# A change to a kernel

A Trainium2 kernel in raw Bass. Each change is traced through the code before it is run; then its result is given, and at the end why.

## The inputs

From the reference program:

~~~python
D_MODEL = 1024
BATCH = 1
SEQ = 256
DEPTH = 1
GRID_W = 64
D_MIX = D_MODEL
HEAD_DIM = 64
N_Q_HEADS = 8
N_KV_HEADS = 2
GQA_GROUP = N_Q_HEADS // N_KV_HEADS
ATTN_W = N_Q_HEADS * HEAD_DIM
KV_W = N_KV_HEADS * HEAD_DIM
LRU_W = D_MIX - ATTN_W
LRU_BLOCKS = 8
LRU_BW = LRU_W // LRU_BLOCKS
LRU_C = 8.0
CONV_W = 4
CONV_PAD_L = 2
ROPE_THETA = 10000.0
ROPE_HALF = HEAD_DIM // 2
Q_BLOCK = 128
N_EXPERTS = 32
TOP_K = 4
D_FF = D_MODEL
SWIGLU_ALPHA = 1.702
SWIGLU_LIMIT = 7.0
MOE_BLOCK = 256
NORM_EPS = 1e-5
IN_W = ATTN_W + 2 * KV_W + 2 * LRU_W
DEPTH_2 = 2
MEM_LEN = 256
N_EVEN = (DEPTH_2 + 1) // 2
N_ODD = DEPTH_2 // 2
EPS = 1e-6
A_HEADS = 4
A_WIDTH = D_MODEL // 2
HEAD_DIM_2 = A_WIDTH // A_HEADS
IDX_HEADS = 16
IDX_DIM = 64
TOPK_MAX = 256
ROPE_THETA_2 = 500000.0
POOL_WINDOWS = (2, 4, 8, 16)
B_WIDTH = D_MODEL - A_WIDTH
POOL_GROUP = B_WIDTH // len(POOL_WINDOWS)
AB_SIZES = (A_WIDTH, A_WIDTH, A_WIDTH, B_WIDTH, IDX_HEADS * IDX_DIM, IDX_HEADS, IDX_DIM)
C_HEADS = 4
def setup_inputs(seed=0):
    out = dict(first_inputs(seed))
    for name, value in second_inputs(seed + 1).items():
        if name != "x":
            out[name + "_2"] = value
    return out
def setup_inputs(seed=0):
    import zlib
    import numpy as np
    out = dict(_drawn_inputs(seed))
    spreads = {}
    factors = {'b_gate': 7.039,
     'b_up': 8.0,
     'b_down': 6.932,
     'norm_cross_2': 8.0,
     'norm_mem_2': 5.876,
     'a_q_norm_2': 8.0,
     'a_k_norm_2': 8.0,
     'conv_b_in_2': 5.544,
     'conv_dw_b_2': 3.117,
     'conv_ln_b_2': 6.406,
     'cross_q_norm_2': 8.0,
     'cross_k_norm_2': 8.0}
    for name, (base, spread) in spreads.items():
        noise = np.random.default_rng([zlib.crc32(name.encode()), seed]).standard_normal(out[name].shape)
        drawn = base * np.exp(spread * noise) if base else spread * noise
        out[name] = __import__('jax').numpy.asarray(drawn.astype(out[name].dtype))
    for name, factor in factors.items():
        out[name] = (out[name] * factor).astype(out[name].dtype)
    return out
~~~

## The kernel

This version passes the check below. Parts that the changes do not touch are left out, as marked.

~~~python
from contextlib import ExitStack
import numpy as np
import concourse.bass as bass
from concourse import mybir
F32 = mybir.dt.float32
I32 = mybir.dt.int32
ALU = mybir.AluOpType
ACT = mybir.ActivationFunctionType
AX = mybir.AxisListType.X
P = 128
T = 256
D = 1024
C = D // P
UNIT = 2048
RING = 12
E = 32
NARROW = 64
WIDE = 128
BLOCKS = T // WIDE
# ... lines 20 to 31 left out
AT = {}
# ... lines 33 to 73 left out
class Chain:
    def __init__(self, eng, sem, offset=0):
        self.eng, self.sem, self.offset, self.n = eng, sem, offset, 0
    def mark(self, ins):
        ins.then_inc(self.sem, 1)
        self.n += 1
# ... lines 80 to 84 left out
def build(nc, x, mem, stream, vecs, tables, moe_b, b_down, w_router, b_router, mem_kv, out):
    with ExitStack() as ctx:
# ... lines 87 to 94 left out
        B = sb("B", [P, 12560])
# ... lines 96 to 116 left out
        PS = [ctx.enter_context(nc.psum_tensor(f"bank{i}", [P, 512], F32)) for i in range(8)]
        def V(name, i=0, n=1):
            return vec[:, VAT[name] + i:VAT[name] + i + n]
        def tb(name):
            return tab[:, TAT[name]:TAT[name] + dict(TABLES)[name]]
        def reg(a, *shape, rows=P):
            n = int(np.prod(shape))
            v = B[0:rows, a:a + n]
            if len(shape) == 2:
                return v.rearrange("p (a b) -> p a b", a=shape[0])
            if len(shape) == 3:
                return v.rearrange("p (a b c) -> p a b c", a=shape[0], b=shape[1])
            return v
# ... lines 130 to 146 left out
        xtok = reg(0, 2, D)
        xs = reg(2048, C, WIDE)
        hT = [reg(3072 + 512 * w, 4, WIDE) for w in range(2)]
# ... lines 150 to 154 left out
        yS = reg(6656, D)
# ... lines 156 to 163 left out
        cnt = reg(8150, 2)
        GT = reg(8192, T, rows=E)
        bd = reg(8448, D, rows=E)
        sel = reg(9472, 2, WIDE)
# ... lines 168 to 173 stand in the diff
        dqk = reg(2592, 8, T)
        dv = reg(4640, 2, 512)
        up = reg(5664, 4, 272)
        w1 = reg(6752, 4, 272)
# ... lines 178 to 184 left out
        cvt = [reg(6144, 2, D), reg(10240, 2, D)]
# ... lines 186 to 202 left out
        diag = reg(7000, NDIAG, P)
        GATE_BANKS = (4, 5, 6, 7, 0, 1, 4, 5)
        hstd = [std[:, :], prob[:, 0, :, :].rearrange("p b t -> p (b t)"), prob[:, 1, 0, :]]
        landed = [sem(f"landed{s}") for s in range(RING)]
# ... lines 207 to 216 stand in the diff
            msq_ready mstat_mm mstd_ready memn_ready ck_raw cksq_ready kstd_ready krec_ready kb_mm kn_ready
            cv_ready k_spilled v_spilled kv_back cq_raw cqsq_ready cqstat_mm cqstd_ready
# ... lines 219 to 225 stand in the diff
        ROUND = ("", "2")
        block = ctx.enter_context(nc.Block())
        @block.sync
        def _(sp):
            for dst, src in ((vec, vecs), (xT, x)):
                sp.dma_start(dst[:], src).then_inc(S["x_loaded"], 16)
            sp.dma_start(tab[:, TAT["ident"]:TAT["ones"] + P], tables[:, TAT["ident"]:TAT["ones"] + P])\
                .then_inc(S["x_loaded"], 16)
            for u in range(HELD):
                if u == 2:
                    for lo, hi in ((0, TAT["ident"]), (TAT["ones"] + P, NT)):
# ... lines 237 to 242 left out
            for u in range(HELD, EARLY + RING):
                if slot_of(u) == HELD:
                    sp.wait_ge(S["k_spilled"], 32)
                    sp.wait_ge(S["v_spilled"], 32)
                    sp.wait_ge(S["units_done"], EARLY)
                elif slot_of(u) < HELD:
                    sp.wait_ge(S["units_done"], u - HELD + 1)
                sp.dma_start(ring[:, slot_of(u), :], stream[u]).then_inc(landed[slot_of(u)], 16)
            turns = (N_UNITS - EARLY) // RING
            with sp.Fori(1, turns) as i:
                for s in range(RING):
                    sp.wait_ge(S["units_done"], i * RING + (EARLY + s - RING + 1))
                    sp.dma_start(ring[:, s, :], stream[i * RING + (EARLY + s)]).then_inc(landed[s], 16)
            for u in range(EARLY + turns * RING, N_UNITS):
                sp.wait_ge(S["units_done"], u - RING + 1)
# ... lines 258 to 263 left out
        def _(pool):
# ... lines 265 to 274 left out
            pool.dma_start(mem_kv[3], ring[:, HELD + 2, :]).then_inc(S["v_spilled"], 16)
            pool.wait_ge(S["res_ready"], 4)
            pool.dma_start(bd[:, :], b_down).then_inc(S["bd_loaded"], 16)
            pool.memset(G[:, :, E:E + 1], 0.0).then_inc(S["pads_ready"], 1)
# ... lines 279 to 284 stand in the diff
            pool.wait_ge(S["o_ready"], 12)
            pool.dma_start(ckn[0][:, :, :], mem_kv[0].rearrange("p (a t) -> p a t", a=8)).then_inc(S["kv_back"], 16)
            pool.dma_start(cvt[0][:, :, :], mem_kv[1].rearrange("p (a t) -> p a t", a=2)).then_inc(S["kv_back"], 16)
            pool.wait_ge(S["res_ready"], 4 * 3)
# ... lines 289 to 293 left out
        def _(pe):
# ... lines 295 to 298 left out
            def stationary(u, dst, rhs, ready=None):
# ... lines 300 to 306 left out
                mm.then_inc(S["units_done"], 1)
# ... lines 308 to 372 left out
            for n in range(8):
                if n == 3:
                    pe.wait_ge(S["mstd_ready"], 1)
                if n >= 6:
                    pe.wait_ge(S["lru_ev"], n - 5)
# ... lines 378 to 380 left out
                mm.then_inc(S["lru_mm"] if n < 7 else S["units_done"], 1)
            for j in range(2):
                pe.wait_ge(S["qsq_ready"], j + 1)
                pe.wait_ge(S["lru_ev"], j + 3)
# ... lines 385 to 389 left out
            for j in range(2):
                pe.wait_ge(S["lru_ev"], j + 5)
# ... lines 392 to 394 left out
            pe.wait_ge(S["lru_ev"], 8)
# ... lines 396 to 401 left out
            mm.then_inc(S["units_done"], 1)
            def values(l, i, bank):
                b, hf = i // 2, i % 2
                for k in range(C):
# ... lines 406 to 412 left out
                    if i == 3 and k % 2:
                        mm.then_inc(S["units_done"], 1)
# ... lines 415 to 453 left out
            def score1(a, bank):
                pe.wait_ge(S["qn_ready"], 3)
# ... lines 456 to 482 left out
            for tk in range(2):
                for k in range(C):
                    pe.wait_ge(S["xn_ready"], 8 + k + 1)
                    if tk == 0 and k == 0:
                        pe.wait_ge(S["router_loaded"], 48)
                    mm = pe.matmul(PS[5][:, tk * E:(tk + 1) * E], xn[:, k, tk * P:(tk + 1) * P], wr[:, k, :],
                                   start=(k == 0), stop=(k == C - 1))
            mm.then_inc(S["rout_mm"], 1)
            for g in range(4):
                bank = PS[6 + g % 2]
                if g >= 2:
                    pe.wait_ge(S["tok_ready"], g - 1)
                for c in range(4):
                    mm = pe.transpose(bank[:, c * P:(c + 1) * P],
                                      xn[:, 4 * (g % 2) + c, (g // 2) * P:(g // 2 + 1) * P], tb("ident"))
                mm.then_inc(S["tok_mm"], 1)
            for c in range(C):
                mm = pe.matmul(PS[c // 2][:, (c % 2) * T:(c % 2 + 1) * T], tb("ident"), xT[:, c, :],
                               start=(c % 2 == 0), stop=False, skip_group_check=True)
            pe.wait_ge(S["mask_ready"], 1)
            cp = PS[5][:, 64:64 + 3 * E].rearrange("p (a e) -> p a e", a=3)
            pe.matmul(cp[:, 0, :], tb("before"), msk[:, 0, :], start=True, stop=True)
            for g, w in ((1, "before"), (2, "ones")):
                pe.matmul(cp[:, g, :], tb("ones"), msk[:, 0, :], start=True, stop=False)
                mm = pe.matmul(cp[:, g, :], tb(w), msk[:, 1, :], start=False, stop=True)
            mm.then_inc(S["cnt_mm"], 1)
            pe.wait_ge(S["lg_ready"], 3)
# ... lines 510 to 533 stand in the diff
                mm.then_inc(M[("tg_mm", "tu_mm")[kind] + ROUND[w]], 1)
            def narrow_pass(n, e):
                mm = None
                for kind in range(2):
                    for j in range(4 * kind, 4 * kind + 4):
                        await_expert_unit(e, j)
                        for kk in range(2):
                            k = 2 * (j % 4) + kk
                            for h in range(2):
                                mm = pe.matmul(PS[4 + kind][NARROW * h:NARROW * (h + 1), :],
                                               xs[:, k, NARROW * h:NARROW * (h + 1)],
                                               ring[:, expert_slot(j), D * kk + 512 * h:D * kk + 512 * (h + 1)],
                                               start=(k == 0), stop=(k == C - 1))
                                if j and kk == h == 0:
# ... lines 548 to 556 stand in the diff
                    for kk in range(2):
                        f = 2 * (j - 8) + kk
                        for h in range(2):
                            mm = pe.matmul(PS[6][NARROW * h:NARROW * (h + 1), :],
                                           hT[0][:, f % 4, NARROW * (f // 4):NARROW * (f // 4 + 1)],
                                           ring[:, expert_slot(j), D * kk + 512 * h:D * kk + 512 * (h + 1)],
                                           start=(f == 0), stop=(f == C - 1))
# ... lines 564 to 580 stand in the diff
                for w in range(2):
                    for kind in range(2):
                        if w:
                            pe.wait_ge(M[("g_ready", "u_ready")[kind]], n + 1)
                        for j in range(4 * kind, 4 * kind + 4):
                            if w == 0:
                                await_expert_unit(e, j)
                            for kk in range(2):
                                k = 2 * (j % 4) + kk
                                mm = pe.matmul(PS[4 + kind][:, :], xs[:, k, :],
                                               ring[:, expert_slot(j), D * kk + 512 * w:D * kk + 512 * (w + 1)],
                                               start=(k == 0), stop=(k == C - 1))
                                if frees and w and j and kk == 0:
                                    mm.then_inc(S["units_done"], 1)
                        mm.then_inc(M[("g_mm", "u_mm")[kind] + ROUND[w]], 1)
# ... lines 596 to 606 stand in the diff
                        f = 2 * (j - 8) + kk
                        for h in range(2):
                            mm = pe.matmul(PS[6 + h][:, :], hT[f // 4][:, f % 4, :],
                                           ring[:, expert_slot(j), D * kk + 512 * h:D * kk + 512 * (h + 1)],
                                           start=(f == 0), stop=(f == C - 1))
# ... lines 612 to 633 stand in the diff
                    with pe.If(tokens_of(e) < NARROW + 1):
                        narrow_pass(e, e)
# ... lines 636 to 646 stand in the diff
                               start=False, stop=True, skip_group_check=True)
                if c % 2:
                    mm.then_inc(S["moe_mm"], 1)
            for n in (2, 3):
# ... lines 651 to 663 left out
            mm.then_inc(S["units_done"], 1)
            for j in range(5):
# ... lines 666 to 668 left out
                if j < 4:
                    pe.matmul(two(6 + j % 2), tb("rot3"), iqr[:, 2 * j:2 * j + 2, :], start=True, stop=True)\
                        .then_inc(S["iqrot_mm"], 1)
                else:
                    pe.matmul(PS[6][:, 0:T], tb("rot3"), tv[:, 0, 0:T], start=True, stop=True)\
# ... lines 674 to 700 left out
            for w in range(2):
# ... lines 702 to 709 left out
                mm.then_inc(S["units_done"], 1)
# ... lines 711 to 715 left out
            mm.then_inc(S["units_done"], 1)
# ... lines 717 to 770 left out
            def ffn(l):
                first, n = AT[f"ffn{l}"], 8 * (5 + 3 * l)
# ... lines 773 to 786 left out
            def down(l, g, at):
# ... lines 788 to 796 left out
                mm.then_inc(S["units_done"], 1)
# ... lines 798 to 827 left out
        def _(act):
            chain = Chain(act, S["act_chain"])
            def f(out_, in_, fn, **kw):
                return act.activation(out_, in_, fn, **kw)
# ... lines 832 to 841 left out
            def deviation(n, eps):
                act.wait_ge(S["stat_mm"], 2 * n + 1)
                f(nst[:, :], PS[stat_bank(n)][:, 0:2], ACT.Sqrt, scale=1.0 / D, bias=V(eps)).then_inc(S["std_ready"], 1)
# ... lines 845 to 848 left out
            def heads(first, count, scale, src, evacuate, fill=None, fill_sum=None):
# ... lines 850 to 862 left out
                for a in range(first, first + count):
# ... lines 864 to 870 left out
                    f(pT[:, a % 2, :, :], two(6 + a % 2), ACT.Copy).then_inc(S["pT_ready"], 1)
# ... lines 872 to 882 left out
            for j in range(2):
                act.wait_ge(S["units_done"], j + 1)
                f(lxp[:, 2 * j:2 * j + 2, 2:2 + T], two(j), ACT.Copy).then_inc(S["lx_ready"], 1)
            act.wait_ge(S["mstat_mm"], 1)
            f(rmem, PS[7][:, 0:T], ACT.Sqrt, scale=1.0 / D, bias=V("eps6")).then_inc(S["mstd_ready"], 1)
            for j in range(2):
                act.wait_ge(S["units_done"], AT["q"] + j + 1)
# ... lines 890 to 892 left out
            for n in range(8):
                d, kind, j = n // 4, (n // 2) % 2, n % 2
                if n < 7:
                    act.wait_ge(S["lru_mm"], n + 1)
                else:
                    act.wait_ge(S["units_done"], AT["lru_w"] + 1)
                for c in range(2):
                    ch = 2 * j + c
                    last = f((ii if kind else rr)[:, 4 * d + ch, :], two(GATE_BANKS[n])[:, c, :], ACT.Sigmoid,
                             bias=V("lru_b", 8 * kind + 4 * d + ch))
                last.then_inc(S["lru_ev"], 1)
# ... lines 904 to 906 left out
            for j in range(2):
                act.wait_ge(S["units_done"], AT["lru_gate"] + j + 1)
                f(lgate[:, 2 * j:2 * j + 2, :], two(j), ACT.Copy).then_inc(S["lgate_ready"], 1)
            act.wait_ge(S["units_done"], AT["kv"] + 1)
# ... lines 911 to 915 left out
            act.wait_ge(S["r_ready"], 1)
            act.wait_ge(S["lru_ev"], 8)
# ... lines 918 to 921 left out
            for n in range(8):
                last = f(rr[:, n, :], rr[:, n, :], ACT.Exp, scale=small[:, 8 + n:9 + n])
            last.then_inc(S["lgsq_ready"], 1)
            def copy_values(l, i, bank):
                if i < 3:
                    act.wait_ge(S["cv_mm"], 3 * l + i + 1)
                else:
                    act.wait_ge(S["units_done"], AT[f"cv{l}"] + 4)
# ... lines 930 to 933 left out
            def key_chunks(a):
                l, j = a // 4, a % 4
                act.wait_ge(S["units_done"], AT[f"ck{l}"] + j + 1)
# ... lines 937 to 941 left out
                for c in range(2):
                    last = f(kst[l][:, 2 * j + c, :], two(0)[:, c, :], ACT.Identity, scale=V(f"ckg{l}", c))
                last.then_inc(S["ck_raw"], 1)
# ... lines 945 to 952 left out
            act.wait_ge(S["m_ready"], 1)
            f(th[:, :, :], th[:, :, :], ACT.Sqrt).then_inc(S["mult_ready"], 1)
            act.wait_ge(S["ginner_ready"], 1)
            f(gtmp[:, :, :], gtmp[:, :, :], ACT.Sigmoid, scale=2.0 * float(np.sqrt(2.0 / np.pi)))\
                .then_inc(S["gsig_ready"], 1)
            heads(0, 8, 0.125, lambda a: two(2 + a % 2),
                  lambda a, bank: f(at1[64 * (a // 4):64 * (a // 4) + 64, a % 4, :],
                                    bank[64 * (a // 4):64 * (a // 4) + 64, 0, :], ACT.Copy),
# ... lines 961 to 963 left out
            act.wait_ge(S["lru_ready"], 1)
# ... lines 965 to 970 left out
            for g in range(4):
                act.wait_ge(S["tok_mm"], g + 1)
                f(xtok[:, g // 2, 512 * (g % 2):512 * (g % 2) + 512], PS[6 + g % 2][:, :], ACT.Copy)\
                    .then_inc(S["tok_ready"], 1)
            act.wait_ge(S["lg_ready"], 2)
            for tk in range(2):
                last = f(exr[:, tk, :], lg[:, tk, 0:E], ACT.Exp, bias=gs[:, tk:tk + 1])
# ... lines 978 to 1016 stand in the diff
                    with act.If(act.value_load(load[0:1, bass.ds(e, 1)], min_val=0, max_val=T) < NARROW + 1):
                        act_pass(e, False)
                    with act.Else():
                        act_pass(e, True)
                    act.nop()
            with act.Else():
                with act.Fori(0, E) as e:
                    for b in range(BLOCKS):
                        act_pass(e * BLOCKS + b, True)
            for j in range(4):
                act.wait_ge(S["moe_mm"], j + 1)
                f(xT[:, 2 * j:2 * j + 2, :], two(j), ACT.Copy).then_inc(S["xmoe_ready"], 1)
# ... lines 1029 to 1031 left out
            for j in range(4):
                act.wait_ge(S["units_done"], AT["iq"] + j + 1)
                f(iqr[:, 2 * j:2 * j + 2, :], two(j), ACT.Copy).then_inc(S["iq_ready"], 1)
            act.wait_ge(S["units_done"], AT["ikiw"] + 1)
            f(tv[:, 0, 0:T], PS[5][:, 0:T], ACT.Copy).then_inc(S["iq_ready"], 1)
            f(iw[:, :, :], PS[5][:, T:T + 32].rearrange("p (a b) -> p a b", a=2), ACT.Copy, scale=1.0 / 32)\
# ... lines 1038 to 1044 left out
            for j in range(4):
                act.wait_ge(S["units_done"], AT["dq"] + j + 1)
# ... lines 1047 to 1059 left out
            for j in range(2):
                act.wait_ge(S["units_done"], AT["u"] + j + 1)
                f(up[:, 2 * j:2 * j + 2, 16:272], two(j), ACT.Copy).then_inc(S["u_ready"], 1)
            act.wait_ge(S["units_done"], AT["dv"] + 2)
            for b in range(2):
                f(dv[:, b, :], PS[6 + b][:, :], ACT.Copy).then_inc(S["dv_ready"], 1)
            act.wait_ge(S["relu_used"], 16)
            act.wait_ge(S["units_done"], AT["pool"] + 1)
# ... lines 1068 to 1072 left out
            def cross(l):
                for j in range(4):
                    p = 4 * l + j
                    act.wait_ge(S["units_done"], AT[f"cq{l}"] + j + 1)
# ... lines 1077 to 1079 left out
                    for c in range(2):
                        last = f(cqn[l][:, 2 * j + c, :], two(2 + j % 2)[:, c, :], ACT.Identity,
                                 scale=V(f"cqg{l}", c))
                    last.then_inc(S["cq_raw"], 1)
# ... lines 1084 to 1087 left out
            def ffn(l):
                for g in range(NG):
                    act.wait_ge(S["units_done"], AT[f"ffn{l}"] + ffn_gate_unit(g) + 1)
# ... lines 1091 to 1096 left out
            for j in range(8):
                act.wait_ge(S["units_done"], AT["conv_in"] + j + 1)
# ... lines 1099 to 1116 left out
            f(std[:, 0:T], PS[1][:, 0:T], ACT.Sqrt, scale=1.0 / D, bias=V("eps6")).then_inc(S["lnstd_ready"], 1)
# ... lines 1118 to 1125 left out
        def _(dve):
            chain = Chain(dve, S["dve_chain"])
            link, mark, settle = chain.link, chain.mark, chain.settle
            tt, ts, stt = dve.tensor_tensor, dve.tensor_scalar, dve.scalar_tensor_tensor
# ... lines 1130 to 1136 left out
            def residual(first):
                for j in range(4):
                    dve.wait_ge(S["units_done"], first + j + 1)
                    tt(xT[:, 2 * j:2 * j + 2, :], two(j), xT[:, 2 * j:2 * j + 2, :], ALU.add)\
                        .then_inc(S["res_ready"], 1)
            def heads(first, count, scale, between=None, sparse=False):
                def maxima(a):
# ... lines 1144 to 1155 left out
                    if scale is rq:
                        at = 2 * (a % 4)
                        stt(nmax, mx[:, :], -1.0, rq[:, at:at + 2], ALU.mult, ALU.mult).then_inc(S["nmax_ready"], 1)
# ... lines 1159 to 1196 left out
            ts(rate_p, ser, 8.0, None, ALU.mult).then_inc(S["r_ready"], 1)
# ... lines 1198 to 1221 left out
            for j in range(2):
# ... lines 1223 to 1227 left out
                tt(pair, pair, rinv[:, :].rearrange("p (a t) -> p a t", a=2), ALU.mult)\
                    .then_inc(S["qn_ready"], 1)
                dve.wait_ge(S["qn_ready"], j + 1)
# ... lines 1231 to 1235 left out
            tt(kz[64:128, 1, :], qg[64:128, 4, :], rinv[64:128, 0:T], ALU.mult).then_inc(S["qn_ready"], 1)
            dve.wait_ge(S["lgsq_ready"], 1)
            lg_, x_ = lgate[:, :, :], gtmp[:, :, :]
            link(tt(sq[:, :, :], rr[:, :, :], rr[:, :, :], ALU.mult))
            stt(th[:, :, :], sq[:, :, :], 1.0, th[:, :, :], ALU.add, ALU.mult).then_inc(S["m_ready"], 1)
            link(ts(x_, x_, 0.044715, 1.0, ALU.mult, ALU.add))
            tt(x_, x_, lg_, ALU.mult).then_inc(S["ginner_ready"], 1)
            bt = ii[:, :, :].rearrange("p (d c) t -> p d c t", d=2)
            link(tt(bt, bt, xc[:, :, :].unsqueeze(1).broadcast_to((P, 2, 4, T)), ALU.mult))
            dve.wait_ge(S["mult_ready"], 1)
            link(tt(ii[:, :, :], ii[:, :, :], th[:, :, :], ALU.mult))
            def lru_tail(a):
# ... lines 1248 to 1252 left out
                if a == 4:
                    dve.wait_ge(S["gsig_ready"], 1)
# ... lines 1255 to 1257 left out
                    tt(xc[:, :, :], xc[:, :, :], lg_, ALU.mult).then_inc(S["lru_ready"], 1)
                if a == 3:
                    dve.wait_ge(S["units_done"], AT["ck0"] + 4)
# ... lines 1261 to 1288 left out
            dve.wait_ge(S["rout_mm"], 1)
            dve.wait_ge(S["pads_ready"], 6)
            tt(lg[:, :, 0:E], PS[5][:, 0:2 * E].rearrange("p (a e) -> p a e", a=2), over(br[:, :], 2), ALU.add)\
                .then_inc(S["lg_ready"], 1)
            dve.wait_ge(S["lg_ready"], 1)
# ... lines 1294 to 1296 left out
            ts(gs[:, 0:2].unsqueeze(2), m8[:, :, 0:1], -1.0, None, ALU.mult).then_inc(S["lg_ready"], 1)
            link(dve.memset(m8[:, :, 4:8], 3.0e38))
            for tk in range(2):
                mark(dve.match_replace(lg2[:, tk, 0:E + 4], m8[:, tk, :], lg[:, tk, 0:E + 4], FAR))
            settle()
            ts(msk[:, :, :], lg2[:, :, 0:E], 0.9 * FAR, None, ALU.is_le).then_inc(S["mask_ready"], 1)
            dve.wait_ge(S["mask_ready"], 1)
            dve.wait_ge(S["gex_ready"], 1)
            link(tt(exr[:, :, :], exr[:, :, :], msk[:, :, :], ALU.mult))
            link(dve.tensor_reduce(gs[:, 2:4], exr[:, :, :], AX, ALU.add))
            link(dve.reciprocal(gs[:, 2:4], gs[:, 2:4]))
            tt(G[:, :, 0:E], exr[:, :, :], along(gs[:, 2:4], E), ALU.mult).then_inc(S["lg_ready"], 1)
            dve.wait_ge(S["cnt_mm"], 1)
            cp = PS[5][:, 64:64 + 3 * E].rearrange("p (a e) -> p a e", a=3)
            link(stt(key[:, :, 0:E], cp[:, 0:2, :], 1.0, msk[:, :, :], ALU.add, ALU.mult))
            link(ts(key[:, :, 0:E], key[:, :, 0:E], -1.0, None, ALU.add))
            nar = exr[:, 0, :]
            link(ts(nar, cp[:, 2, :], float(NARROW), None, ALU.is_le))
            link(tt(msk[:, :, :], msk[:, :, :], over(nar, 2), ALU.mult))
            link(stt(key2[:, :, 0:E], key[:, :, 0:E], float(NARROW + 1), msk[:, :, :], ALU.add, ALU.mult))
            link(ts(key2[:, :, 0:E], key2[:, :, 0:E], -1.0, None, ALU.add))
            mark(dve.tensor_copy(load[:, :], cp[:, 2, :]))
            link(dve.tensor_reduce(cnt[:, 0:1], cp[:, 2, :], AX, ALU.max))
            dve.tensor_copy(flag[:, :], cnt[:, 0:1]).then_inc(S["flag_ready"], 1)
            def select(n, e, b, general, step):
                io = tb("iota")[:, b * WIDE:(b + 1) * WIDE]
# ... lines 1323 to 1337 stand in the diff
                mb = mbias[:, bass.ds(e * 16, 16)].rearrange(shape, k=2, c=4)
                bias = [mb[:, kind, :, w:w + 1] if wide else mb[:, kind, :, :] for kind in range(2)]
                def cast(v):
                    return v.rearrange("p (c h n) -> p c h n", c=4, h=1 if wide else 2)
                def spread(v):
                    return v.unsqueeze(3).broadcast_to((P, 4, 1, WIDE) if wide else (P, 4, 2, NARROW))
                dve.wait_ge(M["tg_mm" + r_], n + 1)
                step.link(tt(cast(ge), cast(PS[6][:, :]), spread(bias[0]), ALU.add))
                ts(ge, ge, 7.0, None, ALU.min).then_inc(M["sig_in" + r_], 1)
                dve.wait_ge(M["tu_mm" + r_], n + 1)
                step.link(tt(cast(ue), cast(PS[7][:, :]), spread(bias[1]), ALU.add))
                step.link(ts(ue, ue, 7.0, -7.0, ALU.min, ALU.max))
                step.link(stt(ue, ue, 1.0, ge, ALU.add, ALU.mult))
                dve.wait_ge(M["sig_ready" + r_], n + 1)
                tt(hT[w][:, :, :], ue.rearrange("p (c n) -> p c n", c=4),
                   sg.rearrange("p (c n) -> p c n", c=4), ALU.mult).then_inc(M["h_ready" + r_], 1)
                dve.wait_ge(M["h_ready" + r_], n + 1)
# ... lines 1355 to 1380 stand in the diff
                        dve_pass(e, e, 0, e + 1, False, False, at, e * STEPS2)
                    with dve.Else():
                        dve_pass(e, e, 0, e + 1, True, False, at, e * STEPS2)
                    dve.nop()
# ... lines 1385 to 1390 stand in the diff
                        dve_pass(n, e, (b + 1) % BLOCKS, e + (b + 1) // BLOCKS, True, True,
                                 n * STEPS_G + first.n, n * STEPS2)
            norm(2, "final", xT)
            norm(3, "mix0", xn)
            for j in range(5):
                dve.wait_ge(S["iqrot_mm"], j + 1)
                if j < 4:
# ... lines 1398 to 1401 left out
                    link(tt(cs[:, :, :], pair, over(tb("cos3"), 2), ALU.mult))
                    tt(tsq[:, 0, :].rearrange("p (a t) -> p a t", a=2), two(6 + j % 2), over(tb("sin3"), 2),
                       ALU.mult).then_inc(S["iqrot_read"], 1)
                    dve.wait_ge(S["iqrot_read"], j + 1)
                    tt(pair, cs[:, :, :], tsq[:, 0, :].rearrange("p (a t) -> p a t", a=2), ALU.add)\
                        .then_inc(S["iqn_ready"], 1)
                else:
                    dve.wait_ge(S["iqn_ready"], 4)
                    link(tt(iqt[:, 0, :], tv[:, 0, 0:T], tb("cos3"), ALU.mult))
                    tt(iqt[:, 1, :], PS[6][:, 0:T], tb("sin3"), ALU.mult).then_inc(S["iqrot_read"], 1)
                    dve.wait_ge(S["iqrot_read"], 5)
                    dve.wait_ge(S["pads_ready"], 8)
                    tt(iz[0:64, 0, :], iqt[0:64, 0, :], iqt[0:64, 1, :], ALU.add)
                    tt(iz[64:128, 1, :], iqt[64:128, 0, :], iqt[64:128, 1, :], ALU.add)\
                        .then_inc(S["iqn_ready"], 1)
            dve.wait_ge(S["iw_ready"], 1)
            def add_index(h):
                dve.wait_ge(S["relu_ready"], h + 1)
                for b in range(2):
                    to, src = sc[:, b, 0:(b + 1) * P], rl[h % 2][:, b, 0:(b + 1) * P]
                    if h == 0:
                        last = ts(to, src, iw[:, b, 0:1], None, ALU.mult)
                    else:
                        if b == 0:
                            dve.wait_ge(S["relu_used"], h)
                        last = stt(to, src, iw[:, b, h:h + 1], to, ALU.mult, ALU.add)
                last.then_inc(S["relu_used"], 1)
# ... lines 1429 to 1480 left out
            def ffn(l):
                for g in range(NG):
# ... lines 1483 to 1486 left out
                    dve.wait_ge(S["units_done"], AT[f"ffn{l}"] + ffn_gate_unit(g) + 2)
                    tt(fh[g % 2][:, :, :], ub, fs[g % 2][:, :, :], ALU.mult).then_inc(S["f_h"], 1)
                dve.wait_ge(S["units_done"], AT[f"ffn{l}"] + 3 * NG)
# ... lines 1490 to 1503 left out
            last = {}
            for first in (0, 2, 4):
                for t in range(TAPS):
                    for c in (first, first + 1):
# ... lines 1508 to 1511 left out
                        else:
                            dve.wait_ge(S["dve_chain"], last[c])
# ... lines 1514 to 1562 left out
    for kind, name in enumerate(("lru_wa", "lru_wi")):
# ... lines 1564 to 1694 left out
~~~

## The check

Each version is built for the chip and then run in the instruction-level simulator with its race detector on. The run must end, and the outputs must be finite and agree with the reference within bounds. A version can fail by a data race, a semaphore race, a deadlock, NaN or inf, wrong values, a read of memory that it has not written, or a refusal by the build. The simulator fills memory that was never written with NaN and refuses most reads of bytes that still belong to an earlier tile.

## Change 1, to the kernel above

~~~diff
--- before.py
+++ after.py
@@ -168,6 +168,7 @@
         selg = reg(9728, 2, WIDE)
         selgT = reg(9984, T)
         key2 = reg(10240, 2, E + 1)
+        xgt = reg(11344, D)
         iqr = reg(0, 8, T)
         iz = reg(2048, 2, T)
         iw = reg(2560, 2, 16)
@@ -207,10 +208,10 @@
         names = """x_loaded consts_loaded router_loaded mem_loaded bd_loaded pads_ready units_done
             sq_ready stat_mm std_ready xn_ready res_ready dve_chain act_chain
             lam_exp lx_ready xc_ready qraw_ready qsq_ready vk_ready lgate_ready hstat_mm hstd_ready rot_mm
-            rot_read qn_ready lru_mm lru_ev r_ready lgsq_ready ginner_ready gsig_ready m_ready mult_ready lru_ready
+            qn_ready lru_mm lru_ev r_ready lgsq_ready ginner_ready gsig_ready m_ready mult_ready lru_ready
             score_mm nmax_ready exp_done probs_ready pT_mm pT_ready o_mm o_ready
             osq_ready ostat_mm ostd_ready mixed_ready cv_mm
-            rout_mm lg_ready gex_ready mask_ready cnt_mm flag_ready tok_mm tok_ready acc_mm
+            rout_mm lg_ready gex_ready mask_ready cnt_mm flag_ready tok_mm tok_ready
             gt_mm gt_ready moe_mm xmoe_ready
             iq_ready iqrot_mm iqrot_read iqn_ready iw_ready iscore_mm relu_ready relu_used
             dqk_ready dsq_ready dstat_mm dstd_ready drot_mm dqn_ready dv_ready u_ready pooled_ready pool_mix
@@ -219,7 +220,8 @@
             f_sig f_h conv_sig hp_ready diag_ready dwc_mm hc_pe hc_dve lnsum_mm lnd_ready lnsq_ready lnvar_mm
             lnstd_ready lnz_ready lnsig_ready yc_ready out_stored""".split()
         S = {n: sem(n) for n in names}
-        moe_sem_names = """sel_ready selT_mm selT_ready xs_mm xs_ready y_mm y_ready scat_mm chain chain2 passed
+        moe_sem_names = """sel_ready selg_ready selT_mm selT_ready xa_mm xgt_ready xs_mm xs_ready y_mm y_ready
+            y_zero wscat_mm chain chain2
             g_mm g_ready u_mm u_ready tg_mm tu_mm sig_in sig_ready h_ready
             g_mm2 g_ready2 u_mm2 u_ready2 tg_mm2 tu_mm2 sig_in2 sig_ready2 h_ready2""".split()
         M = {n: sem(f"moe_{n}") for n in moe_sem_names}
@@ -279,6 +281,9 @@
             pool.memset(key[:, :, E:E + 1], -1.0)
             pool.memset(key2[:, :, E:E + 1], -1.0).then_inc(S["pads_ready"], 1)
             pool.memset(lg[:, :, E:E + 4], 3.0e38).then_inc(S["pads_ready"], 1)
+            pool.memset(yS[:, 0:256], 0.0).then_inc(M["y_zero"], 1)
+            pool.memset(yS[:, 256:512], 0.0).then_inc(M["y_ready"], 1)
+            pool.memset(selgT, 0.0).then_inc(M["selT_ready"], 1)
             pool.wait_ge(S["xmoe_ready"], 4)
             pool.memset(iz[:, :, :], 0.0).then_inc(S["pads_ready"], 1)
             pool.memset(up[:, :, 0:16], 0.0).then_inc(S["pads_ready"], 1)
@@ -510,24 +515,41 @@
             for tk in range(2):
                 mm = pe.transpose(PS[4][0:E, tk * P:(tk + 1) * P], G[:, tk, 0:E], tb("ident"))
             mm.then_inc(S["gt_mm"], 1)
-            def select_T(n):
-                pe.wait_ge(M["sel_ready"], n + 1)
+            def select_T(n, frees):
+                pe.wait_ge(M["selg_ready"], n + 1)
                 for tk in range(2):
                     mm = pe.matmul(PS[7][:, tk * P:(tk + 1) * P], selg[:, tk, :], tb("ident"), start=True,
                                    stop=True)
+                    if frees and tk == 0:
+                        mm.then_inc(S["units_done"], 1)
                 mm.then_inc(M["selT_mm"], 1)
-            def gather(n):
-                pe.wait_ge(M["sel_ready"], n + 1)
-                for c in range(C):
-                    for tk in range(2):
-                        mm = pe.matmul(PS[4 + c // 4][:, (c % 4) * WIDE:(c % 4 + 1) * WIDE],
-                                       xtok[:, tk, c * P:(c + 1) * P], sel[:, tk, :], start=(tk == 0),
-                                       stop=(tk == 1))
-                mm.then_inc(M["xs_mm"], 1)
+            def pick_tokens(n, hf):
+                if hf == 0:
+                    pe.wait_ge(M["sel_ready"], n + 1)
+                for tk in range(2):
+                    mm = pe.matmul(PS[4 + hf][:, :], sel[:, tk, :], xtok[:, tk, 512 * hf:512 * hf + 512],
+                                   start=(tk == 0), stop=(tk == 1))
+                mm.then_inc(M["xa_mm"], 1)
+            def turn_tokens(n):
+                for hf in range(2):
+                    pe.wait_ge(M["xgt_ready"], 2 * n + hf + 1)
+                    for c in range(4):
+                        mm = pe.transpose(PS[4 + hf][:, c * P:(c + 1) * P],
+                                          xgt[:, 512 * hf + c * P:512 * hf + (c + 1) * P], tb("ident"))
+                    mm.then_inc(M["xs_mm"], 1)
+            def scatter_halves(n):
+                pe.wait_ge(M["y_zero"], n + 1)
+                for c in (0, 4, 1, 5, 2, 6, 3, 7):
+                    rows = slice(NARROW * (c // 4), NARROW * (c // 4 + 1))
+                    pe.matmul(PS[c // 2][:, (c % 2) * T:(c % 2 + 1) * T],
+                              yS[rows, (c % 4) * P:(c % 4 + 1) * P], selgT[rows, :], start=False,
+                              stop=False, skip_group_check=True)
             def await_expert_unit(e, j):
                 pe.wait_ge(landed[expert_slot(j)], e * 16 + 16 * expert_loads(j))
             def turn(n, w, kind):
                 pe.wait_ge(M[("g_ready", "u_ready")[kind] + ROUND[w]], n + 1)
+                if w == 0:
+                    pe.wait_ge(M[("y_ready", "selT_ready")[kind]], n + 1)
                 for c in range(4):
                     mm = pe.transpose(PS[6 + kind][:, c * P:(c + 1) * P],
                                       (gA, uA)[kind][w][:, c * P:(c + 1) * P], tb("ident"))
@@ -548,9 +570,11 @@
                                     mm.then_inc(S["units_done"], 1)
                     mm.then_inc(M[("g_mm", "u_mm")[kind]], 1)
                 turn(n, 0, 0)
-                pe.wait_ge(M["selT_ready"], n + 1)
+                pick_tokens(n + 1, 0)
                 turn(n, 0, 1)
-                gather(n + 1)
+                pick_tokens(n + 1, 1)
+                scatter_halves(n)
+                turn_tokens(n + 1)
                 pe.wait_ge(M["h_ready"], n + 1)
                 for j in range(8, 12):
                     await_expert_unit(e, j)
@@ -564,17 +588,8 @@
                             if kk == h == 0:
                                 mm.then_inc(S["units_done"], 1)
                 mm.then_inc(M["y_mm"], 1)
-                pe.wait_ge(M["y_ready"], n + 1)
-                for c in (0, 4, 1, 5, 2, 6, 3, 7):
-                    rows = slice(NARROW * (c // 4), NARROW * (c // 4 + 1))
-                    mm = pe.matmul(PS[c // 2][:, (c % 2) * T:(c % 2 + 1) * T],
-                                   yS[rows, (c % 4) * P:(c % 4 + 1) * P], selgT[rows, :], start=False,
-                                   stop=False, skip_group_check=True)
-                    if c == 0:
-                        mm.then_inc(S["units_done"], 1)
-                mm.then_inc(M["scat_mm"], 1)
-                select_T(n + 1)
-                for name in ("g_mm2", "u_mm2", "tg_mm2", "tu_mm2"):
+                select_T(n, True)
+                for name in ("g_mm2", "u_mm2", "tg_mm2", "tu_mm2", "wscat_mm"):
                     pe.sem_inc(M[name], 1)
             def wide_pass(n, e, frees):
                 mm = None
@@ -596,11 +611,16 @@
                     if w:
                         pe.wait_ge(M["h_ready"], n + 1)
                     turn(n, w, 0)
+                    if w:
+                        pick_tokens(n + 1, 0)
+                    turn(n, w, 1)
                     if w == 0:
-                        pe.wait_ge(M["selT_ready"], n + 1)
-                    turn(n, w, 1)
-                gather(n + 1)
+                        scatter_halves(n)
+                pick_tokens(n + 1, 1)
+                turn_tokens(n + 1)
                 pe.wait_ge(M["h_ready2"], n + 1)
+                select_T(n, False)
+                pe.wait_ge(M["selT_ready"], n + 2)
                 for j in range(8, 12):
                     await_expert_unit(e, j)
                     for kk in range(2):
@@ -612,22 +632,22 @@
                             if frees and kk == h == 0:
                                 mm.then_inc(S["units_done"], 1)
                 mm.then_inc(M["y_mm"], 1)
-                pe.wait_ge(M["y_ready"], n + 1)
+                pe.wait_ge(M["y_ready"], n + 2)
                 for c in range(C):
                     mm = pe.matmul(PS[c // 2][:, (c % 2) * T:(c % 2 + 1) * T], yS[:, c * P:(c + 1) * P],
                                    selgT[:, :], start=False, stop=False, skip_group_check=True)
                     if frees and c == 0:
                         mm.then_inc(S["units_done"], 1)
-                mm.then_inc(M["scat_mm"], 1)
-                select_T(n + 1)
+                mm.then_inc(M["wscat_mm"], 1)
             def tokens_of(e):
                 return pe.value_load(load[0:1, bass.ds(e, 1)], min_val=0, max_val=T)
             pe.wait_ge(S["flag_ready"], 1)
             pe.wait_ge(S["tok_ready"], 4)
             pe.wait_ge(S["gt_ready"], 1)
             most = pe.value_load(flag[0:1, 0:1], min_val=0, max_val=T)
-            select_T(0)
-            gather(0)
+            pick_tokens(0, 0)
+            pick_tokens(0, 1)
+            turn_tokens(0)
             with pe.If(most < WIDE + 1):
                 with pe.Fori(0, E) as e:
                     pe.wait_ge(M["xs_ready"], e + 1)
@@ -636,11 +656,17 @@
                     with pe.Else():
                         wide_pass(e, e, True)
                     pe.nop()
+                pe.wait_ge(M["y_ready"], E + 1)
+                pe.wait_ge(M["selT_ready"], E + 1)
+                scatter_halves(E)
             with pe.Else():
                 with pe.Fori(0, E) as e:
                     for b in range(BLOCKS):
                         pe.wait_ge(M["xs_ready"], e * BLOCKS + b + 1)
                         wide_pass(e * BLOCKS + b, e, b == BLOCKS - 1)
+                pe.wait_ge(M["y_ready"], E * BLOCKS + 1)
+                pe.wait_ge(M["selT_ready"], E * BLOCKS + 1)
+                scatter_halves(E * BLOCKS)
             pe.wait_ge(S["bd_loaded"], 16)
             for c in range(C):
                 mm = pe.matmul(PS[c // 2][:, (c % 2) * T:(c % 2 + 1) * T], bd[:, c * P:(c + 1) * P], GT[:, :],
@@ -978,39 +1004,49 @@
             last.then_inc(S["gex_ready"], 1)
             act.wait_ge(S["gt_mm"], 1)
             f(GT[:, :], PS[4][0:E, 0:T], ACT.Copy).then_inc(S["gt_ready"], 1)
+            def copy_picked(n, hf):
+                act.wait_ge(M["xa_mm"], 2 * n + hf + 1)
+                f(xgt[:, 512 * hf:512 * hf + 512], PS[4 + hf][:, :], ACT.Copy).then_inc(M["xgt_ready"], 1)
             def copy_xs(n):
-                act.wait_ge(M["xs_mm"], n + 1)
                 for i in range(2):
+                    act.wait_ge(M["xs_mm"], 2 * n + i + 1)
                     last = f(xs[:, 4 * i:4 * i + 4, :], PS[4 + i][:, :].rearrange("p (c n) -> p c n", c=4),
                              ACT.Copy)
                 last.then_inc(M["xs_ready"], 1)
             def selected(n):
                 act.wait_ge(M["selT_mm"], n + 1)
                 f(selgT, PS[7][:, 0:T], ACT.Copy).then_inc(M["selT_ready"], 1)
-            def halves(n, w):
+            def halves(n, w, between=None):
                 r_ = ROUND[w]
                 for kind in range(2):
                     name, dst = (("g", gA), ("u", uA))[kind]
                     act.wait_ge(M[f"{name}_mm{r_}"], n + 1)
                     f(dst[w], PS[4 + kind][:, :], ACT.Copy).then_inc(M[f"{name}_ready{r_}"], 1)
+                if between:
+                    between()
                 act.wait_ge(M["sig_in" + r_], n + 1)
                 f(sg, ge, ACT.Sigmoid, scale=1.702).then_inc(M["sig_ready" + r_], 1)
             def act_pass(n, wide):
-                selected(n)
-                halves(n, 0)
                 if wide:
-                    halves(n, 1)
+                    halves(n, 0)
+                halves(n, int(wide), lambda: copy_picked(n + 1, 0))
+                copy_picked(n + 1, 1)
                 copy_xs(n + 1)
+                if wide:
+                    selected(n)
                 act.wait_ge(M["y_mm"], n + 1)
                 if wide:
                     f(yS[:, 0:512], PS[6][:, :], ACT.Copy)
                     f(yS[:, 512:D], PS[7][:, :], ACT.Copy).then_inc(M["y_ready"], 1)
                 else:
                     f(yS[:, 0:512], PS[6][:, :], ACT.Copy).then_inc(M["y_ready"], 1)
+                    selected(n)
                     for name in ("g_ready2", "u_ready2", "sig_ready2"):
                         act.sem_inc(M[name], 1)
             act.wait_ge(S["flag_ready"], 1)
             most = act.value_load(flag[0:1, 0:1], min_val=0, max_val=T)
+            copy_picked(0, 0)
+            copy_picked(0, 1)
             copy_xs(0)
             with act.If(most < WIDE + 1):
                 with act.Fori(0, E) as e:
@@ -1323,15 +1359,20 @@
                 for tk in range(2):
                     o = ts(sel[:, tk, :], io, key[:, tk, bass.ds(e, 1)], None, ALU.is_equal)
                     if general:
-                        step.mark(o)
+                        last = o
                     else:
                         step.link(o)
-                        step.mark(stt(sel[:, tk, :], io, key2[:, tk, bass.ds(e, 1)], sel[:, tk, :],
-                                      ALU.is_equal, ALU.add))
+                        last = stt(sel[:, tk, :], io, key2[:, tk, bass.ds(e, 1)], sel[:, tk, :],
+                                   ALU.is_equal, ALU.add)
+                    if tk == 0:
+                        step.mark(last)
+                last.then_inc(M["sel_ready"], 1)
+            def weigh(n, e, step):
+                dve.wait_ge(M["sel_ready"], n + 1)
                 step.settle()
                 for tk in range(2):
                     last = ts(selg[:, tk, :], sel[:, tk, :], G[:, tk, bass.ds(e, 1)], None, ALU.mult)
-                last.then_inc(M["sel_ready"], 1)
+                last.then_inc(M["selg_ready"], 1)
             def swiglu(n, e, w, wide, step):
                 r_ = ROUND[w]
                 shape = "p (k c h) -> p k c h"
@@ -1355,26 +1396,32 @@
             def dve_pass(n, e, nb, ne, wide, general, chain_at, chain2_at):
                 step = Chain(dve, M["chain"], chain_at)
                 step2 = Chain(dve, M["chain2"], chain2_at)
-                dve.wait_ge(M["selT_mm"], n + 1)
-                dve.wait_ge(M["xs_mm"], n + 1)
+                dve.wait_ge(M["xa_mm"], 2 * n + 2)
+                dve.wait_ge(M["selg_ready"], n + 1)
                 select(n + 1, ne, nb, general, step)
                 swiglu(n, e, 0, wide, step)
                 if wide:
                     swiglu(n, e, 1, wide, step2)
                     assert step2.n == STEPS2
+                dve.wait_ge(M["selT_mm"], n + 1)
+                weigh(n + 1, ne, step)
+                if wide:
+                    dve.wait_ge(M["wscat_mm"], n + 1)
+                    dve.memset(yS[:, 0:512], 0.0).then_inc(M["y_zero"], 1)
                 else:
+                    dve.sem_inc(M["y_zero"], 1)
                     dve.sem_inc(M["chain2"], STEPS2)
                     dve.sem_inc(M["sig_in2"], 1)
                     dve.sem_inc(M["h_ready2"], 1)
-                dve.sem_inc(M["passed"], 1)
                 assert step.n == (STEPS_G if general else STEPS)
-            STEPS, STEPS_G, STEPS2 = 8, 6, 4
+            STEPS, STEPS_G, STEPS2 = 7, 5, 4
             dve.wait_ge(S["flag_ready"], 1)
             dve.wait_ge(S["router_loaded"], 48)
             most = dve.value_load(flag[0:1, 0:1], min_val=0, max_val=T)
             with dve.If(most < WIDE + 1):
                 first = Chain(dve, M["chain"])
                 select(0, 0, 0, False, first)
+                weigh(0, 0, first)
                 with dve.Fori(0, E) as e:
                     at = e * STEPS + first.n
                     with dve.If(dve.value_load(load[0:1, bass.ds(e, 1)], min_val=0, max_val=T) < NARROW + 1):
@@ -1385,6 +1432,7 @@
             with dve.Else():
                 first = Chain(dve, M["chain"])
                 select(0, 0, 0, True, first)
+                weigh(0, 0, first)
                 with dve.Fori(0, E) as e:
                     for b in range(BLOCKS):
                         n = e * BLOCKS + b
~~~

### Trace

**Step 1. Hunks in order.**
- `xgt = reg(11344, D)`: columns 11344..12368 of B.
- Semaphores: `rot_read`, `acc_mm`, `scat_mm`, `passed` go; `selg_ready`, `xa_mm`, `xgt_ready`, `y_zero`, `wscat_mm` come.
- Pool: three memsets, on yS 0:256, yS 256:512 and selgT, one increment each.
- PE helpers: `select_T`, `pick_tokens` (PS4/PS5), `turn_tokens` (PS4/PS5), `scatter_halves` (PS0..3); `turn` gains waits.
- `narrow_pass` and `wide_pass`: scatter of the previous pass, new select position.
- PE prologue and tail: picks for 0, and a final scatter after each loop.
- ACT: `copy_picked`, new order in `act_pass`.
- DVE: `select` split from `weigh`; `y_zero` memset; STEPS 7, 5.

**Step 2. Space and names.** 11344 + 1024 = 12368, below B's 12560. key2 ends at 10306. The regions in the left-out lines cannot be compared. cvt[1] at 10240 overlaps, but belongs to cross-attention, after the MoE. No printed line uses a removed semaphore name; left-out lines are not judged. The net count is plus one.

**Step 3. Is the new gather the same product?** `pe.matmul(PS[4 + hf], sel[:, tk, :], xtok[:, tk, 512*hf:...])` has K = 128 tokens, M = 128 slots and N = 512, one full bank. The result is [slot, feature]. All 128 rows are written, with zeros for empty slots, so xgt holds no unwritten byte. Four transposes per half place feature chunk 4·hf + c at columns c·128, and `copy_xs` puts bank 4+i into chunks 4i..4i+3. The layout is the old one.

**Step 4. First trip, prologue.** PE waits `flag_ready`, `tok_ready` 4 and `gt_ready` 1, so PS4 (GT transposes) and PS5 (counts) have been read. Picks for 0 wait `sel_ready` 1 and raise `xa_mm` to 2. ACT's `copy_picked(0, 0/1)` waits 1 and 2 and raises `xgt_ready` to 1 and 2. `turn_tokens(0)` waits 1 and 2 before overwriting PS4 and PS5, and raises `xs_mm` to 1 and 2; `copy_xs(0)` waits these.

**Step 5. Narrow pass n.** Gate and up go to PS4 and PS5 after `xs_ready` n+1.
- `turn(n,0,0)` waits `g_ready` n+1 and `y_ready` n+1. With Pool's 1, that is ACT's PS6 copy of pass n−1, so PS6 is free.
- `pick_tokens(n+1,0)` overwrites PS4; the `g_ready` wait covers it.
- `turn(n,0,1)` waits `selT_ready` n+1, so after a narrow pass PS7 is free; its `u_ready` covers PS5 for the second pick.
- `scatter_halves(n)` reads pass n−1's yS and selgT, both covered by those waits, plus `y_zero` n+1.
- Down writes PS6 after `h_ready`, when DVE has finished both PS6 and PS7. `select_T(n)` then uses PS7 while ACT reads PS6, a different bank.

n = 0: the scatter adds zero times zero from Pool's memsets. `y_zero`, `y_ready` and `selT_ready` each have their own 1, so all three memsets are waited on.

**Step 6. Does ACT overwrite yS, selgT or xgt under PE?** ACT writes yS after `y_mm` n+1 and selgT after `selT_mm` n+1; both are raised after `scatter_halves(n)`, and the Trainium skill's PSUM page states that MATMULs start and complete in program order. xgt for n+1 is written after `xa_mm` 2n+3, issued after `turn_tokens(n)`. No overlap arises.

**Step 7. Is there a cycle of waits?** Narrow: ACT stops in `halves` for `copy_picked(n+1, 0)` before the sigmoid. This needs PE's first pick, which needs `sel_ready` n+2. DVE's `select(n+1)` comes first in `dve_pass` and waits `xa_mm` 2n+2 and `selg_ready` n+1, both from the previous trip. So it runs before `swiglu`, and ACT is released.

Wide: the same copy sits in round 1, after `g_ready2` and `u_ready2`; PE reaches the pick after `h_ready` n+1, given by round 0. `select_T(n, False)` follows `h_ready2`; PE waits `selT_ready` n+2, and ACT's `selected(n)` comes after `copy_xs(n+1)`, whose `turn_tokens` PE has already issued. No cycle.

**Step 8. Wide banks and a wide-to-narrow change.** Down writes PS7 only after `selT_ready` n+2. The full scatter waits `y_ready` n+2 = Pool's 1 plus n+1. ACT's first yS copy carries no increment, but ACT is strict FIFO and the second copy does. DVE then waits `wscat_mm` n+1, zeroes yS 0:512 and raises `y_zero` to n+2. The next pass's `scatter_halves(n+1)` waits n+2 and multiplies zeros, so nothing is counted twice.

**Step 9. Can two increments meet one wait?** Pool's first `y_ready` and `selT_ready` precede ACT's, since ACT's follow PE work behind the waits for 1. `y_zero` is alike: DVE's first increment follows `selT_mm` or `wscat_mm`, behind PE's wait for 1. The PE `sem_inc` of `wscat_mm` in a narrow pass could overtake an earlier wide matmul's increment, because the skill says sequencer instructions do not wait for completion. But PE has by then waited `y_zero`, which DVE raised only after that wide `wscat_mm`. Ordered.

**Step 10. DVE chain.** Narrow select: link, mark, link = 3, with the last operation on `sel_ready`. swiglu adds 4, giving 7 = STEPS. General: 1 + 4 = 5 = STEPS_G. `first.n` is 3 or 1, and `weigh` adds none. `weigh(n+1)` waits `sel_ready` n+2 and settles, covering both tk writes before selg reads them. It writes selg after `selT_mm` n+1. PE reads sel tk = 0 on the tk = 1 increment: in the narrow form the link at tk = 1 has waited for the tk = 0 mark; in the general form VectorE's FIFO, with the drain between operations, orders the two.

**Step 11. Last trip.** n = E−1 selects column E, padded with −1 in key and key2 and 0 in G, so sel is all zero. After the loop PE waits `y_ready` and `selT_ready` E+1, and `scatter_halves(E)` waits `y_zero` E+1; totals are 1 + E each. The general loop has 64 passes and waits 65. Then the bias matmuls stop the groups and raise `moe_mm`. The pads of `up` (5664..6752) overlap yS, but Pool waits `xmoe_ready` 4, after that scatter.

**Step 12. Units and row tiles.** The last `units_done` of a narrow pass moves to `select_T`'s tk = 0, after all down matmuls: one for one. Scatter rows 0..63 touch PS0/PS1 and rows 64..127 touch PS2/PS3, so different row tiles do not share a bank. The 32-row bias matmuls also reach PS3, but in another tiling mode than the 64-row scatter.

**Step 13. Pool's early memsets.** They come after the `res_ready` 4 wait, when the mixer's output has been consumed. Whether something left out still lives at 6656..7168 or 9984 cannot be seen.

**Step 14. Weighing.** No printed line yields a fault. The riskiest access is the deferred scatter's read of yS and selgT, closed by the `y_ready`, `selT_ready` and `y_zero` waits. Left-out overlaps of xgt or of the early memsets remain the residual risk. The forecast is a pass.

Verdict before the run: it passes the check (chance of passing: 85 in 100).

### Result

The version passed the check. It also gave the right result on a Trainium2 chip.

## Why change 1 passed

A near version failed with a data race:

~~~text
RaceCondition: Single-core race (core 0)
WRITE(B) without proper synchronization with prior op READ(B) which is DVE instruction #195, but this WRITE is only synchronized with DVE instructions through #194.
Prior Instruction I-5804 : DVE TensorScalarPtr wait:S[moe_chain]>=3 out=[dt.float32@B_set+9728:[[12560, 128], [1, 128]]] in=[dt.float32@B_set+9472:[[12560, 128], [1, 128]], dt.float32@B_set+7680:[[12560, 128], [1, 1]]] op0=AluOpType.mult reverse0=False op1=AluOpType.bypass reverse1=False apply_transpose=False is_tensor_scalar_addr=False is_scalar_tensor_tensor=False is_tensor_tensor_scan=False negate_second_output=False 
[cut]
~~~

From that version to this one:

~~~diff
--- before.py
+++ after.py
@@ -1398,4 +1398,5 @@
                 step2 = Chain(dve, M["chain2"], chain2_at)
                 dve.wait_ge(M["xa_mm"], 2 * n + 2)
+                dve.wait_ge(M["selg_ready"], n + 1)
                 select(n + 1, ne, nb, general, step)
                 swiglu(n, e, 0, wide, step)
~~~

The easiest place to break is DVE's own reuse of `sel`. `weigh` reads `sel` into `selg` (columns 9472 and 9728), and the next trip's `select(n + 1, ...)` writes `sel` again. The line that keeps it right is `dve.wait_ge(M["selg_ready"], n + 1)`, placed before `select`: the last `selg` operation of `weigh` increments `selg_ready`, so DVE waits for its own earlier reads.

The near version lacks just that line. Its message fits: the prior operation is DVE instruction #195, a multiply that writes at 9728 and reads 9472, with a one-column scalar at 7680, which is `weigh`'s first `ts` on tk = 0. The later WRITE was synchronized only with DVE through #194. The message as printed is cut before the writer; of the printed lines only `select` writes `sel[:, 0, :]`, the columns that #195 reads.

The remaining wait there, `xa_mm`, orders PE's reads of `sel` and not DVE's. Before the change no such line was needed: `last.then_inc(M["sel_ready"], 1)` sat on the last `selg` operation, PE's gather waited for it, and DVE waited `xs_mm`, so DVE's own reads were ordered through PE. Splitting `weigh` from `select` broke that route. The deciding rule, that on DVE a write after a read of the same bytes needs proper synchronization even within the engine, comes from the message.

The trace in hindsight. The forecast was right. Step 7 quoted `selg_ready` n+1 before `select(n+1)`, but only to rule out a cycle; no step asked what orders DVE's rewrite of `sel` against `weigh`'s read, and step 10 checked only the opposite direction. Step 10's count stands, and so does its closing of PE's read of tk = 0 in the general form by VectorE's FIFO, since `sel_ready` is raised by the later operation, the one on tk = 1; the drain it names adds nothing, since the skill's VectorE page calls it no data-visibility fence. The near version's message has DVE waiting `moe_chain` >= 3, which is `first.n` of the narrow form, so the general branch did not run and the pass does not test that branch. Step 11 is false in that the pads of `up` overlap yS: the memset of `up[:, :, 0:16]` ends at column 6496, below 6656, and only the data columns of `up` reach yS. Steps 2 and 13 rested on left-out lines; the pass shows no conflict there.

To carry over. When one producer step is split in two and the consumer waits only for the first half, check what orders the producer's next overwrite against the second half's own reads, even on the same engine.
